# Attention scores regrouped into per-head half-array matmuls, with a new q layout in DRAM, a selector-based max guard, and a four-step unit schedule

A Trainium2 kernel in Tile, reviewed for correctness before it was run.

## The reference

~~~python
import jax, jax.numpy as jnp
from jax import lax
import numpy as np
D_MODEL = 1024
BATCH = 1
SEQ = 2048
DEPTH = 2
HEAD_DIM = 64
ATTN_W = D_MODEL // 2
N_Q_HEADS = ATTN_W // HEAD_DIM
N_KV_HEADS = N_Q_HEADS // 4
GQA_GROUP = N_Q_HEADS // N_KV_HEADS
KV_W = N_KV_HEADS * HEAD_DIM
CONV_W = D_MODEL // 4
CONV_HEADS = CONV_W // HEAD_DIM
CONV_K = 3
FFT_W = D_MODEL // 4
FFT_GROUP_DIM = 64
FFT_GROUPS = FFT_W // FFT_GROUP_DIM
MIX_W = ATTN_W + CONV_W + FFT_W
IN_SIZES = (ATTN_W, KV_W, KV_W, ATTN_W, CONV_W, CONV_W, CONV_W, CONV_W, FFT_W, FFT_W)
IN_W = sum(IN_SIZES)
GRID_W = 64
ROPE_THETA = 10000.0
ROPE_HALF = HEAD_DIM // 2
Q_BLOCK = 128
RMS_EPS = 1e-6
LN_EPS = 1e-5
DEEPNORM_ALPHA = (2 * DEPTH) ** 0.25
DEEPNORM_BETA = (8 * DEPTH) ** -0.25
ADA_SCALE = 0.1
kernel_name = "hybrid_parallel_heads_deepnorm_encoder"
def _layer_norm(x, eps):
    xf = x.astype(jnp.float32)
    mu = jnp.mean(xf, axis=-1, keepdims=True)
    xc = xf - mu
    var = jnp.mean(xc * xc, axis=-1, keepdims=True)
    return (xc * lax.rsqrt(var + eps)).astype(x.dtype)
def _rms_norm(x, gain):
    xf = x.astype(jnp.float32)
    y = xf * lax.rsqrt(jnp.mean(xf * xf, axis=-1, keepdims=True) + RMS_EPS)
    return (y * gain.astype(jnp.float32)).astype(x.dtype)
def _axial_angles(seq_len):
    rows = seq_len // GRID_W
    row_pos = jnp.repeat(jnp.arange(rows, dtype=jnp.float32), GRID_W)
    col_pos = jnp.tile(jnp.arange(GRID_W, dtype=jnp.float32), rows)
    inv_freq = 1.0 / (ROPE_THETA ** (jnp.arange(0, ROPE_HALF, 2, dtype=jnp.float32) / ROPE_HALF))
    return row_pos[:, None] * inv_freq, col_pos[:, None] * inv_freq
def _rope_half(x, ang):
    cos = jnp.cos(ang)[:, None, :].astype(x.dtype)
    sin = jnp.sin(ang)[:, None, :].astype(x.dtype)
    x1, x2 = jnp.split(x, 2, axis=-1)
    return jnp.concatenate([x1 * cos - x2 * sin, x2 * cos + x1 * sin], axis=-1)
def _axial_rope(x, row_ang, col_ang):
    xr, xc = jnp.split(x, 2, axis=-1)
    return jnp.concatenate([_rope_half(xr, row_ang), _rope_half(xc, col_ang)], axis=-1)
def _attention(q, k, v):
    b, s = q.shape[0], q.shape[1]
    nb = s // Q_BLOCK
    scale = HEAD_DIM ** -0.5
    qg = q.reshape(b, nb, Q_BLOCK, N_KV_HEADS, GQA_GROUP, HEAD_DIM).transpose(1, 0, 2, 3, 4, 5)
    def block(qb):
        scores = jnp.einsum('bqkgd,bskd->bkgqs', qb, k,
                            preferred_element_type=jnp.float32) * scale
        p = jax.nn.softmax(scores, axis=-1).astype(v.dtype)
        return jnp.einsum('bkgqs,bskd->bqkgd', p, v)
    o = lax.map(block, qg)
    return o.transpose(1, 0, 2, 3, 4, 5).reshape(b, s, ATTN_W)
def _short_conv(u, w):
    s = u.shape[1]
    pad = CONV_K // 2
    up = jnp.pad(u, ((0, 0), (pad, pad), (0, 0)))
    return sum(up[:, j:j + s, :] * w[j] for j in range(CONV_K))
def _fourier(u, f_mix):
    b, s = u.shape[0], u.shape[1]
    ug = u.reshape(b, s, FFT_GROUPS, FFT_GROUP_DIM).astype(jnp.float32)
    f = jnp.fft.fft2(ug, axes=(1, 3), norm='ortho').real.astype(u.dtype)
    f = jnp.einsum('bsgc,gcd->bsgd', f, f_mix)
    return f.reshape(b, s, FFT_W)
def _split_indices():
    return np.cumsum(np.array(IN_SIZES))[:-1].tolist()
def setup_inputs(seed: int = 0) -> dict:
    key = jax.random.key(seed)
    ks = jax.random.split(key, 12)
    f32 = jnp.float32
    x = jax.random.normal(ks[0], (BATCH, SEQ, D_MODEL), f32)
    c = jax.random.normal(ks[1], (BATCH, D_MODEL), f32)
    w_ada = jax.random.normal(ks[2], (DEPTH, D_MODEL, 3 * D_MODEL), f32) * (D_MODEL ** -0.5) * ADA_SCALE
    b_ada = jax.random.normal(ks[3], (DEPTH, 3 * D_MODEL), f32) * 0.01
    w_in = jax.random.normal(ks[4], (DEPTH, D_MODEL, IN_W), f32) * (D_MODEL ** -0.5)
    q_gain = 1.0 + 0.05 * jax.random.normal(ks[5], (DEPTH, HEAD_DIM), f32)
    k_gain = 1.0 + 0.05 * jax.random.normal(ks[6], (DEPTH, HEAD_DIM), f32)
    conv_w = jax.random.normal(ks[7], (DEPTH, CONV_K, CONV_W), f32) * (CONV_K ** -0.5)
    f_mix = jax.random.normal(ks[8], (DEPTH, FFT_GROUPS, FFT_GROUP_DIM, FFT_GROUP_DIM), f32) * (FFT_GROUP_DIM ** -0.5)
    w_out = jax.random.normal(ks[9], (DEPTH, MIX_W, D_MODEL), f32) * (MIX_W ** -0.5) * DEEPNORM_BETA
    ln_g = 1.0 + 0.05 * jax.random.normal(ks[10], (DEPTH, D_MODEL), f32)
    ln_b = 0.01 * jax.random.normal(ks[11], (DEPTH, D_MODEL), f32)
    return {"x": x, "c": c, "w_ada": w_ada, "b_ada": b_ada, "w_in": w_in,
            "q_gain": q_gain, "k_gain": k_gain, "conv_w": conv_w, "f_mix": f_mix,
            "w_out": w_out, "ln_g": ln_g, "ln_b": ln_b}
def reference(x, c, w_ada, b_ada, w_in, q_gain, k_gain, conv_w, f_mix, w_out, ln_g, ln_b):
    b, s, _ = x.shape
    row_ang, col_ang = _axial_angles(s)
    split_idx = _split_indices()
    for l in range(DEPTH):
        mod = c @ w_ada[l] + b_ada[l]
        shift, scale, gate = jnp.split(mod, 3, axis=-1)
        h = _layer_norm(x, LN_EPS) * (1.0 + scale[:, None, :]) + shift[:, None, :]
        proj = h @ w_in[l]
        q, k, v, g_a, cu, cb, cc, g_c, fu, g_f = jnp.split(proj, split_idx, axis=-1)
        q = _axial_rope(_rms_norm(q.reshape(b, s, N_Q_HEADS, HEAD_DIM), q_gain[l]), row_ang, col_ang)
        k = _axial_rope(_rms_norm(k.reshape(b, s, N_KV_HEADS, HEAD_DIM), k_gain[l]), row_ang, col_ang)
        v = v.reshape(b, s, N_KV_HEADS, HEAD_DIM)
        y_attn = _attention(q, k, v) * jax.nn.silu(g_a)
        y_conv = cb * _short_conv(cc * cu, conv_w[l]) * jax.nn.silu(g_c)
        y_four = _fourier(fu, f_mix[l]) * jax.nn.silu(g_f)
        y = jnp.concatenate([y_attn, y_conv, y_four], axis=-1) @ w_out[l]
        x = _layer_norm(DEEPNORM_ALPHA * x + (1.0 + gate[:, None, :]) * y, LN_EPS) * ln_g[l] + ln_b[l]
    return x
_drawn_inputs = setup_inputs
def setup_inputs(seed=0):
    import zlib
    import numpy as np
    out = dict(_drawn_inputs(seed))
    spreads = {}
    factors = {'b_ada': 8.0, 'q_gain': 8.0, 'k_gain': 8.0, 'ln_b': 3.952}
    for name, (base, spread) in spreads.items():
        noise = np.random.default_rng([zlib.crc32(name.encode()), seed]).standard_normal(out[name].shape)
        drawn = base * np.exp(spread * noise) if base else spread * noise
        out[name] = __import__('jax').numpy.asarray(drawn.astype(out[name].dtype))
    for name, factor in factors.items():
        out[name] = (out[name] * factor).astype(out[name].dtype)
    return out
~~~

## The kernel before

This version passed the check below.

Parts that the change does not touch are left out, as marked.

~~~python
import numpy as np
import concourse.bass as bass
import concourse.tile as tile
from concourse import mybir
from concourse.masks import make_identity
F32 = mybir.dt.float32
F32R = mybir.dt.float32r
AF = mybir.ActivationFunctionType
ALU = mybir.AluOpType
AX = mybir.AxisListType
P = 128
D = 1024
S = 2048
DEPTH = 2
NB = D // P
HD = 64
CH = 512
NCH = S // CH
NKT = S // P
NPAIR = 4
ALPHA = (2 * DEPTH) ** 0.25
LN_EPS = 1e-5
RMS_EPS = 1e-6
HALF_CH = NCH // 2
COL_Q0, COL_Q1, COL_KV = 0, 256, 512
COL_GA0, COL_GA1 = 768, 1024
COL_CU, COL_CB, COL_CC, COL_GC = 1280, 1536, 1792, 2048
COL_FU, COL_GF = 2304, 2560
def pairs(t):
    return t.rearrange("p (n two) -> p n two", two=2)
class Trunk:
    def __init__(self, tc, ctx, args):
# ... lines 33 to 38 left out
        pool = lambda name, **kw: ctx.enter_context(tc.tile_pool(name=name, bufs=1, **kw))
        self.sb = pool("sb")
        self.ps = pool("ps", space=bass.MemoryType.PSUM)
        self.dr = pool("dr", space=bass.MemoryType.DRAM)
    BUFS = dict(H=32, KK=16, V=4, WR=5, WH=4, WL=4, TAB=8, XA=4, HS=3, EV=5, QS=4)
    PBUFS = dict(A=7, C=1)
    def t(self, tag, shape, dt=F32, bufs=None):
        self.n += 1
        return self.sb.tile(shape, dt, tag=tag, name=f"{tag}_{self.n}", bufs=bufs or self.BUFS[tag])
    def p(self, tag, shape=(P, CH)):
        self.n += 1
        return self.ps.tile(list(shape), F32, tag=tag, name=f"ps{tag}_{self.n}", bufs=self.PBUFS[tag])
    def const(self, name, shape, dt=F32):
        return self.sb.tile(shape, dt, tag=name, name=name, bufs=1)
    def dram(self, name, shape):
        return self.dr.tile(shape, F32, tag=name, name=name, bufs=1)
    def small(self, tag, shape, dt=F32, bufs=4):
        self.n += 1
        return self.sb.tile(shape, dt, tag=tag, name=f"{tag}_{self.n}", bufs=bufs)
    def setup(self):
        nc = self.nc
        eye = self.t("HS", [P, P])
        make_identity(nc, eye)
        self.identr = self.const("identr", [P, P], F32R)
        nc.vector.tensor_copy(self.identr, eye)
        self.ident = self.identr.bitcast(F32)
        self.mhalf = self.const("mhalf", [P, 8])
        nc.gpsimd.memset(self.mhalf, -0.5)
        self.ones = self.const("ones", [P, 32])
        nc.gpsimd.memset(self.ones, 1.0)
        self.zero = self.const("zero", [P, 4])
        nc.gpsimd.memset(self.zero, 0.0)
        alt = self.const("alt", [P, 2])
        nc.gpsimd.memset(alt[:, 0:1], 1.0)
        nc.gpsimd.memset(alt[:, 1:2], -1.0)
        self.alt = alt.unsqueeze(1).to_broadcast([P, CH // 2, 2])
        self.cT = self.const("cT", [P, NB])
        nc.sync.dma_start(self.cT, self.c[0].rearrange("(b p) -> p b", p=P))
        self.crep = self.t("TAB", [P, NB, 32])
        nc.vector.tensor_copy(self.crep, self.cT.unsqueeze(2).to_broadcast([P, NB, 32]))
        self.q1 = [[self.dram(f"q1_{c}_{g}", [P, 2, 2, CH]) for g in range(2)] for c in range(NCH)]
        self.ga = [[self.dram(f"ga{b}_{c}", [P, CH]) for c in range(NCH)] for b in range(4)]
        self.gf = [[self.dram(f"gf{b}_{c}", [P, CH]) for c in range(NCH)] for b in range(2)]
        self.us = [[self.dram(f"us{b}_{c}", [P, CH]) for c in range(HALF_CH)] for b in range(2)]
# ... lines 83 to 90 left out
        self.bg = []
        self.gq = []
        self.beside = []
        self.later = []
        self.fu_u = {}
        self.sp2 = {}
        self.x1 = [self.dram(f"x1_{s}", [P, D]) for s in range(NKT)]
    def rsqrt(self, out, var, scale, eps, n):
        nc = self.nc
        nc.gpsimd.tensor_scalar(out, var, scale, eps, ALU.mult, ALU.add)
        nc.gpsimd.tensor_tensor(out, out, self.mhalf[:, 0:n], ALU.pow)
    def split(self, hi, lo, src, lo_eng=None, act=False):
        nc = self.nc
        if act:
            nc.scalar.activation(hi, src, AF.Copy)
        else:
            nc.vector.tensor_copy(hi, src)
        (lo_eng or nc.vector).tensor_tensor(lo, src, hi.bitcast(F32), ALU.subtract)
    def mod_start(self, l):
        nc = self.nc
        self.mods[l] = mod = self.small("mod", [P, 3 * NB], bufs=2)
        nc.sync.dma_start(mod, self.b_ada[l].rearrange("(b p) -> p b", p=P))
        nc.vector.tensor_scalar(mod[:, NB:], mod[:, NB:], 1.0, None, ALU.add)
    def mod_first(self, g, tag="H"):
        nc = self.nc
        ps = self.p("A", (P, P))
        for b in range(NB):
            w = self.t(tag, [P, CH])
            nc.sync.dma_start(w, self.w_ada[0, b * P:(b + 1) * P, g * CH:(g + 1) * CH])
            for j in range(4):
                nc.tensor.matmul(ps[32 * j:32 * j + 32, :], self.crep[:, b, :], w[:, j * P:(j + 1) * P],
                                 start=(b == 0), stop=(b == NB - 1))
        self.mod_add(0, g, ps)
# ... lines 124 to 155 left out
    def step(self):
        for g in self.beside:
            next(g, None)
    def row_stats(self, mv, halves, pin=False):
        nc = self.nc
        st = self.small("bst", [P, 2, 6])
# ... lines 162 to 166 left out
    X1_TAGS = ("KK", "KK", "H", "H")
    def h_norm(self, l, ch, tags=("XA",) * 4, pin=False):
        nc = self.nc
        xs = []
# ... lines 171 to 190 left out
    LO_POOL = ()
    H_ACT = (1, 3, 5, 7)
    W_ACT = (True, True)
# ... lines 194 to 236 left out
    LATER = 2
    LATE_STEPS = 2
    HB = (0, 2, 4, 6)
    def tok_group(self, l, col, nperm, hs, half, fn, w=None, late=iter(())):
# ... lines 241 to 262 left out
        if col != COL_KV:
            while self.later:
                self.later.pop(0)()
    def chan_group(self, l, col, hs, half, fn, by_chunk=False, also=(None, (), 0), w=None, chunks=range(HALF_CH)):
        nc = self.nc
        wh, wl = w or self.load_w(l, col, 0)
# ... lines 269 to 299 left out
    def rope_tables(self, l, half):
        nc = self.nc
        cos = self.t("HS", [P, 8, HD])
        sin = self.t("HS", [P, 8, HD])
        nc.sync.dma_start(cos, self.k_cos[:, half * 8:half * 8 + 8, :])
        nc.sync.dma_start(sin, self.k_sin[:, half * 8:half * 8 + 8, :])
        v = lambda t, j: t.rearrange("p s (j a i) -> p s j a i", j=2, a=2)[:, :, j]
        res = []
        for name, gain in (("gq", self.q_gain), ("gk", self.k_gain)):
            g = self.small(name, [P, HD], bufs=1)
            nc.sync.dma_start(g, gain[l].partition_broadcast(P))
            gp = g.rearrange("p (a j i) -> p j a i", a=2, j=2)
            cg = self.t("TAB", [P, 8, HD])
            sg = self.t("TAB", [P, 8, HD])
            for j in range(2):
                bc = lambda jj: gp[:, jj].unsqueeze(1).to_broadcast([P, 8, 2, 16])
                nc.vector.tensor_tensor(v(cg, j), v(cos, j), bc(j), ALU.mult)
                nc.vector.tensor_tensor(v(sg, j), v(sin, j), bc(1 - j), ALU.mult)
            res.append((cg, sg))
        return res
    ROPE_ADD = staticmethod(lambda nc: nc.vector)
    ROPE_MUL = staticmethod(lambda nc: nc.vector)
    W_LO = staticmethod(lambda nc: nc.vector)
    def norm_rope(self, dst, ps, nh, tabs, s8):
        nc = self.nc
        cg, sg = tabs
        W = nh * HD
        sq = self.t("QS", [P, 2, W])
        nc.scalar.activation(sq, ps, AF.Square)
        r = self.small("rq", [P, 2 * nh])
        nc.vector.tensor_reduce(out=r, in_=sq.rearrange("p s (h d) -> p (s h) d", d=HD), axis=AX.X, op=ALU.add)
        self.rsqrt(r, r, 1.0 / HD, RMS_EPS, 2 * nh)
        v4 = lambda t: t.rearrange("p s (h d) -> p s h d", d=HD)
        tb = lambda t: t[:, s8:s8 + 2, :].unsqueeze(2).to_broadcast([P, 2, nh, HD])
        nc.vector.tensor_tensor(v4(dst), v4(ps), tb(cg), ALU.mult)
        t2 = sq
        for j in range(2):
            o = slice(j * 32, j * 32 + 32)
            i = slice((1 - j) * 32, (1 - j) * 32 + 32)
            nc.vector.tensor_tensor(v4(t2)[:, :, :, o], v4(ps)[:, :, :, i],
                                    sg[:, s8:s8 + 2, o].unsqueeze(2).to_broadcast([P, 2, nh, 32]), ALU.mult)
        self.ROPE_ADD(nc).tensor_tensor(dst, dst, t2, ALU.add)
        d3 = dst.rearrange("p s (h d) -> p (s h) d", d=HD)
        self.ROPE_MUL(nc).tensor_tensor(d3, d3, r.unsqueeze(2).to_broadcast([P, 2 * nh, HD]), ALU.mult)
    def do_q(self, l, grp, tabs):
        def fn(ps, s0):
            qn = self.t("XA", [P, 2, 256])
            self.norm_rope(qn, ps, 4, tabs, s0 % 8)
            self.later.append(lambda: q_trans(s0 // 4, slice(s0 % 4 * P, s0 % 4 * P + 2 * P), qn))
        def q_trans(ch, sl, qn):
            nc = self.nc
            pt = self.p("C", (P, 2, 2, P))
            for r in range(2):
                for s2 in range(2):
                    nc.tensor.transpose(out=pt[:, r, s2, :], in_=qn[:, s2, r * P:(r + 1) * P], identity=self.ident)
            hi = self.t("EV", [P, 2, 2 * P], F32R)
            lo = self.t("EV", [P, 2, 2 * P], F32R)
            self.split(hi, lo, pt.rearrange("p r s n -> p r (s n)"), act=True)
            for h in range(2):
                r, o = slice(h * HD, (h + 1) * HD), slice((1 - h) * HD, (2 - h) * HD)
                nc.sync.dma_start(self.q1[ch][grp][r, :, h, sl], hi.bitcast(F32)[r])
                nc.sync.dma_start(self.q1[ch][grp][o, :, h, sl], lo.bitcast(F32)[r])
        return fn
    def do_kv(self, l, tabs):
        def fn(ps, s0):
            nc = self.nc
            ch, s = s0 // 4, s0 % 4
            if s == 0:
                self.V[ch] = self.t("V", [P, 4, P])
                for kv in range(2):
                    self.kk1[kv][ch] = self.t("KK", [P, CH], F32R)
                    self.kk2[kv][ch] = self.t("KK", [P, CH], F32R)
            nc.scalar.activation(self.V[ch][:, s:s + 2, :], ps[:, :, P:], AF.Copy)
            kn = self.t("QS", [P, 2, P])
            self.norm_rope(kn, ps[:, :, 0:P], 2, tabs, s0 % 8)
            kh = self.t("EV", [P, 2, 2, P], F32R)
            kl = self.t("TAB", [P, 2, 2, 2 * HD], F32R)
            khf = kh.bitcast(F32)
            k4 = kn.rearrange("p s (h d) -> p s h d", d=HD)
            nc.vector.tensor_copy(kh[:, :, :, 0:HD], k4)
            nc.vector.tensor_copy(kh[:, :, :, HD:], k4)
            nc.vector.tensor_tensor(kl[:, :, :, HD:], k4, khf[:, :, :, 0:HD], ALU.subtract)
            kl3 = kl.rearrange("p a b d -> p (a b) d")
            nc.vector.tensor_copy(kl3[:, :, 0:1], self.ones[:, 0:4].unsqueeze(2))
            nc.vector.tensor_copy(kl3[:, :, 1:HD], self.zero.unsqueeze(2).to_broadcast([P, 4, HD - 1]))
            self.later.append(lambda: k_trans(ch, slice(s * P, s * P + 2 * P), kh, kl))
        def k_trans(ch, sl, kh, kl):
            nc = self.nc
            for tag, src, dst in (("C", kh, self.kk1), ("A", kl, self.kk2)):
                pt = self.p(tag, (P, 2, 2, P))
                for kv in range(2):
                    for s2 in range(2):
                        nc.tensor.transpose(out=pt.bitcast(F32R)[:, kv, s2, :], in_=src[:, s2, kv, :], identity=self.identr)
                for kv in range(2):
                    nc.scalar.activation(dst[kv][ch][:, sl], pt[:, kv].rearrange("p a b -> p (a b)"), AF.Copy)
        return fn
    def spill(self, dst, func):
        def fn(ps, ct, ch):
# ... lines 398 to 400 left out
            nc.sync.dma_start(dst[ct][ch], e)
        return fn
    def conv_groups(self, l, hs, half):
        nc = self.nc
        if half == 0:
            self.cw = self.small("cw", [P, 2, 3], bufs=2)
            for ct in range(2):
                nc.sync.dma_start(self.cw[:, ct, :], self.conv_w[l, :, ct * P:(ct + 1) * P].rearrange("k p -> p k"))
            self.cedge = self.small("cedge", [P, 2, 3], bufs=2)
        cw, edge = self.cw, self.cedge
        w = lambda ct, k: cw[:, ct, k:k + 1]
# ... lines 412 to 415 left out
        def cc(ps, ct, ch):
            mm = m[ct, ch]
            nc.vector.tensor_tensor(mm, ps, mm, ALU.mult)
            t[ct, ch] = tt = self.t("QS", [P, CH])
            nc.vector.tensor_scalar(tt, mm, w(ct, 1), None, ALU.mult)
            stt = nc.vector.scalar_tensor_tensor
            stt(tt[:, 1:], mm[:, 0:CH - 1], w(ct, 0), tt[:, 1:], ALU.mult, ALU.add)
            stt(tt[:, 0:CH - 1], mm[:, 1:], w(ct, 2), tt[:, 0:CH - 1], ALU.mult, ALU.add)
            if ch % HALF_CH:
                pm, pt = m[ct, ch - 1], t[ct, ch - 1]
                stt(tt[:, 0:1], pm[:, CH - 1:CH], w(ct, 0), tt[:, 0:1], ALU.mult, ALU.add)
                stt(pt[:, CH - 1:CH], mm[:, 0:1], w(ct, 2), pt[:, CH - 1:CH], ALU.mult, ALU.add)
            elif ch:
                stt(tt[:, 0:1], edge[:, ct, 0:1], w(ct, 0), tt[:, 0:1], ALU.mult, ALU.add)
                fix = self.small("cfix", [P, 1])
                stt(fix, mm[:, 0:1], w(ct, 2), edge[:, ct, 1:2], ALU.mult, ALU.add)
                nc.vector.tensor_tensor(fix, fix, edge[:, ct, 2:3], ALU.mult)
                nc.sync.dma_start(self.yc[ct][ch - 1][:, CH - 1:CH], fix)
            if ch == HALF_CH - 1:
# ... lines 435 to 454 left out
    def in_proj(self, l, h0, h1, late, pre, w_fu):
        self.V = [None] * NCH
        self.kk1 = [[None] * NCH for _ in range(2)]
        self.kk2 = [[None] * NCH for _ in range(2)]
        for half in range(2):
            if half:
# ... lines 461 to 464 left out
            (tq, tk), w = pre
            fu = self.fold(l) if half else self.spill(self.us, AF.Copy)
            self.tok_group(l, COL_KV, P, hs, half, self.do_kv(l, tk), w, late)
            if l == half == 0:
                self.chan_group(l, COL_FU, hs, half, fu, w=w_fu, chunks=(1,))
                self.beside.append(self.mod_steps([(0, 4), (0, 5)] + [(1, g) for g in range(4)]))
            elif half == 0:
                self.beside = [self.mod_steps([(1, 4), (1, 5)])]
            self.tok_group(l, COL_Q0, 256, hs, half, self.do_q(l, 0, tq))
# ... lines 474 to 479 left out
            if half == 0:
                if l == 0:
                    self.beside.append(self.dft_steps())
                self.chan_group(l, COL_GF, hs, half, self.spill(self.gf, AF.Silu))
                self.chan_group(l, COL_GA0, hs, half, self.spill(self.ga[0:2], AF.Silu))
                xs2 = self.h_norm(l, HALF_CH, pin=True)
                xs3 = self.h_norm(l, HALF_CH + 1, ("KK",) * 4)
                h0 = [], []
                trans = self.h_trans_steps(l, xs2, *h0)
                self.chan_group(l, COL_GA1, hs, half, self.spill(self.ga[2:4], AF.Silu), by_chunk=True,
                                also=(trans, self.HB, 2))
                for _ in trans:
                    pass
            else:
                self.cm = self.fourier_mix_mats(l)
                pre = self.first_unit(l)
                self.chan_group(l, COL_GF, hs, half, self.spill(self.gf, AF.Silu), also=(pre, (7,), 0))
                self.chan_group(l, COL_GA0, hs, half, self.spill(self.ga[0:2], AF.Silu), also=(pre, (3, 7), 0))
                self.chan_group(l, COL_GA1, hs, half, self.spill(self.ga[2:4], AF.Silu), also=(pre, (3, 7), 0))
                for _ in pre:
                    pass
    def fourier_mix_mats(self, l):
        nc = self.nc
        cm = [[self.small(f"cm{k}{b}", [P, P], bufs=1) for b in range(2)] for k in range(2)]
        for b in range(2):
            fm = self.small("fm", [P, HD], bufs=2)
            nc.sync.dma_start(fm, self.f_mix[l, 2 * b:2 * b + 2].rearrange("g c d -> (g c) d"))
            for k in range(2):
                if b == 0:
                    ct = self.t("HS", [P, P])
                    nc.sync.dma_start(ct, self.k_cdft[k])
                    self.cd = getattr(self, "cd", {})
                    self.cd[k] = ct
                ps = self.p("A", (P, HD))
                nc.tensor.matmul(ps, self.cd[k], fm, start=True, stop=True)
                nc.vector.memset(cm[k][b], 0.0)
                nc.vector.tensor_copy(cm[k][b][0:HD, 0:HD], ps[0:HD, :])
                nc.vector.tensor_copy(cm[k][b][HD:, HD:], ps[HD:, :])
        return cm
    def fold_load(self, b):
        self.fu_u[b] = []
        for c in range(HALF_CH):
            ut = self.t("EV", [P, CH])
            self.nc.sync.dma_start(ut, self.us[b][c])
            self.fu_u[b].append(ut)
    def fold(self, l):
        nc = self.nc
# ... lines 527 to 529 left out
        def fn(ps, b, ch):
            u0, u1 = self.fu_u[b]
            if ch == HALF_CH:
                E1, O1 = self.t("QS", [P, CH]), self.t("QS", [P, CH])
                u20 = self.small("u20", [P, 1], bufs=2)
                tt(E1[:, 1:], u1[:, 1:], rev(ps), ALU.add)
                tt(O1[:, 1:], u1[:, 1:], rev(ps), ALU.subtract)
                nc.vector.tensor_copy(u20, ps[:, 0:1])
                held[b] = E1, O1, u20
                return
            E1, O1, u20 = held.pop(b)
            E0, O0 = self.t("QS", [P, CH]), self.t("QS", [P, CH])
            tt(E0[:, 1:], u0[:, 1:], rev(ps), ALU.add)
            tt(O0[:, 1:], u0[:, 1:], rev(ps), ALU.subtract)
            tt(E1[:, 0:1], u1[:, 0:1], ps[:, 0:1], ALU.add)
            tt(O1[:, 0:1], u1[:, 0:1], ps[:, 0:1], ALU.subtract)
            f0, f1 = self.t("EV", [P, CH]), self.t("EV", [P, CH])
            tt(f0[:, 1:], E0[:, 1:], rev(E1), ALU.add)
            tt(f1[:, 1:], O0[:, 1:], rev(O1), ALU.subtract)
            tt(E0[:, 1:], E0[:, 1:], rev(E1), ALU.subtract)
            tt(O0[:, 1:], O0[:, 1:], rev(O1), ALU.add)
            tt(f0[:, 0:1], u0[:, 0:1], u20, ALU.add)
            nc.vector.memset(f1[:, 0:1], 0.0)
            tt(E0[:, 0:1], u0[:, 0:1], u20, ALU.subtract)
            nc.vector.tensor_copy(O0[:, 0:1], O1[:, 0:1])
            if b == 0:
                self.fold_load(1)
            for k, f in enumerate((f0, f1, E0, O0)):
                nc.sync.dma_start(self.fd[b][k], f)
            sp2 = self.sp2[b] = self.small(f"sp2{b}", [P, 2], bufs=1)
            nc.vector.tensor_copy(sp2[:, 0:1], E1[:, 0:1])
            tmp = self.t("HS", [P, CH])
# ... lines 562 to 565 left out
    def fourier(self, l):
# ... lines 567 to 591 left out
        for k in range(4):
            par, q = divmod(k, 2)
            A = []
# ... lines 595 to 607 left out
            for b in range(2):
                if k == 0:
                    pp = self.p("A", (P, 2))
                    nc.tensor.matmul(pp, cm[0][b], self.sp2[b], start=True, stop=True)
                    so[b] = self.small(f"so{b}", [P, 2], bufs=1)
                    nc.vector.tensor_copy(so[b], pp)
                ah, al = A[b]
                acc = self.p("A")
                for s in range(4):
                    th, tl = tabs[s]
                    nc.tensor.matmul(acc, ah[:, s, :], th, start=(s == 0), stop=False)
                    nc.tensor.matmul(acc, ah[:, s, :], tl, start=False, stop=False)
                    nc.tensor.matmul(acc, al[:, s, :], th, start=False, stop=(s == 3))
                if q == 0:
                    yv[b] = self.t("H", [P, CH])
                    if par == 0:
                        nc.vector.scalar_tensor_tensor(pairs(yv[b]), self.alt, so[b][:, 0:1], pairs(acc), ALU.mult, ALU.add)
                    else:
                        nc.scalar.activation(yv[b], acc, AF.Copy)
                else:
                    for i in range(2):
                        j0 = 256 * i
                        tt(y[b][i][:, par:CH:2], yv[b][:, j0:j0 + 256], acc[:, j0:j0 + 256], ALU.add)
                    for ja, jb in self.mirror_runs(par, 1 - par, CH):
                        c, o = divmod(S - 2 * ja - par, CH)
                        end = o - 2 * (jb - ja)
                        tt(y[b][c][:, o:(end if end >= 0 else None):-2], yv[b][:, ja:jb], acc[:, ja:jb], ALU.subtract)
                    if par == 0:
                        nc.vector.tensor_copy(y[b][2][:, 0:1], so[b][:, 1:2])
                if b and k < 3:
                    tabs = tables(k + 1)
                yield
        gs = []
        for b in range(2):
            for c in range(NCH):
                g = self.t("H", [P, CH])
                nc.sync.dma_start(g, self.gf[b][c])
                gs.append((b, c, g))
        yield
        yield
        for b, c, g in gs:
            nc.gpsimd.tensor_tensor(y[b][c], y[b][c], g, ALU.mult)
            nc.sync.dma_start(self.yf[b][c], y[b][c])
            yield
    @staticmethod
    def mirror_runs(par, ja, jb):
        runs = []
        j = ja
        while j < jb:
            c = (S - 2 * j - par) // CH
            k = j
            while k < jb and (S - 2 * k - par) // CH == c:
                k += 1
            runs.append((j, k))
            j = k
        return runs
    LEAD = 6
    BATCHES = ((0, 1, 2), (3, 4, 5), (6, 7), (8, 9, 10), (11, 12, 13), (14, 15))
    NBT = len(BATCHES)
    def q_load(self, u):
        src = self.q1[u["ch"]][u["pr"] // 2][:, u["pr"] % 2]
        u["qq1"] = [self.t("TAB", [P, CH], F32R) for _ in range(2)]
        for h in range(2):
            self.nc.sync.dma_start(u["qq1"][h].bitcast(F32), src[:, h, :])
        u["qq2"], u["mx"] = [], [self.small("mx", [P, 4, 4]) for _ in range(2)]
        u["nm"] = self.small("nm", [P, 2, 4], F32R, bufs=3)
    def q_copy(self, u, h):
        src = self.q1[u["ch"]][u["pr"] // 2][:, u["pr"] % 2, h, :]
        q2 = self.t("QS", [P, CH], F32R)
        for r in ([slice(0, P)] if h else [slice(0, HD), slice(HD, P)]):
            dr = r if h else slice(HD - r.start, P - r.start)
            self.nc.sync.dma_start(q2.bitcast(F32)[dr], src[r])
        u["qq2"].append(q2)
    def row_max(self, u, i):
        nc = self.nc
        s, kc = i // 4, i % 4
        pss = [self.p("A") for _ in range(2)]
        for h in range(2):
            r = slice(h * HD, (h + 1) * HD)
            nc.tensor.matmul(pss[h], u["qq1"][h][r, s * P:(s + 1) * P], self.kk1[u["kv"]][kc][r], start=True, stop=True)
        def reduce():
            for h in range(2):
                nc.vector.tensor_reduce(out=u["mx"][h][:, s, kc:kc + 1], in_=pss[h], axis=AX.X, op=ALU.max)
            if i == 15:
                for h in range(2):
                    nc.vector.tensor_reduce(out=u["nm"][:, h, :], in_=u["mx"][h], axis=AX.X, op=ALU.max, negate=True)
                self.gq.append(u)
        return reduce
    def guard_row(self, u):
        nc = self.nc
        ps = self.p("A", (8, P))
        nc.tensor.transpose(out=ps.bitcast(F32R), in_=u["nm"].rearrange("p h s -> p (h s)"), identity=self.identr)
        nt = self.t("HS", [8, P], F32R)
        nc.vector.tensor_copy(nt, ps)
        for h in range(2):
            nc.sync.dma_start(u["qq2"][h].bitcast(F32)[0:1, :], nt.bitcast(F32)[4 * h:4 * h + 4, :])
    def max_before(self, i):
        for ui, u in enumerate(self.units):
            o = i - 16 * ui
            if o == -6:
                self.q_load(u)
            elif o in (8, 10):
                self.q_copy(u, o // 2 - 4)
    def max_pairs(self, pairs):
        while self.gq:
            self.guard_row(self.gq.pop(0))
        todo = [self.row_max(self.units[j // 16], j % 16) for j in pairs if 0 <= j < 16 * len(self.units)]
        for reduce in todo:
            reduce()
    def first_unit(self, l):
        self.units = [dict(ch=ch, pr=pr, kv=pr // 2) for ch in range(NCH) for pr in range(NPAIR)]
        for i in range(-6, NKT + self.LEAD, 2):
            self.max_before(i)
            self.max_before(i + 1)
            self.max_pairs((i, i + 1))
            yield
    def background(self):
        while self.bg:
            try:
                next(self.bg[0])
                return
            except StopIteration:
                self.bg.pop(0)
    DVE_KT = (0, 3, 8, 11), range(NKT)
    def scores(self, u, kt):
        nc = self.nc
        kv = u["kv"]
        if kt == 0:
            u["P"], u["acc"], u["pend"] = {}, {"p": None, "d": None}, {"p": [], "d": []}
        u["P"][kt] = pt = self.t("WL" if kt % 2 else "XA", [P, 2, CH])
        ks = slice((kt % 4) * P, (kt % 4 + 1) * P)
        for h in range(2):
            ps = self.p("A")
            nc.tensor.matmul(ps, self.kk1[kv][kt // 4][:, ks], u["qq1"][h], start=True, stop=False)
            nc.tensor.matmul(ps, self.kk2[kv][kt // 4][:, ks], u["qq2"][h], start=False, stop=True)
            nc.scalar.activation(pt[:, h, :], ps, AF.Exp, scale=HD ** -0.5)
    def weigh(self, u, kt):
        nc = self.nc
        kv = u["kv"]
        if kt == 0:
            u["pv"] = self.p("C")
        v = self.V[kt // 4][:, kt % 4, kv * HD:(kv + 1) * HD]
        pt = u["P"].pop(kt)
        for h in range(2):
            nc.tensor.matmul(u["pv"][h * HD:(h + 1) * HD, :], v, pt[:, h, :], start=(kt == 0), stop=(kt == NKT - 1))
        w = "d" if kt in self.DVE_KT[u is self.units[-1]] else "p"
        eng = nc.vector if w == "d" else nc.gpsimd
        acc, pend = u["acc"], u["pend"]
        if acc[w] is None:
            pend[w].append(pt)
            if len(pend[w]) == 2:
                acc[w] = self.t("WH", [P, 2, CH])
                eng.tensor_tensor(acc[w], pend[w][0], pend[w][1], ALU.add)
        else:
            eng.tensor_tensor(acc[w], acc[w], pt, ALU.add)
    def sums(self, u):
        nc = self.nc
        sm = self.p("A", (P, 256))
        accs = [a for a in u["acc"].values() if a is not None]
        for a in accs:
            for i in range(4):
                nc.tensor.matmul(sm[32 * i:32 * i + 32, :], self.ones,
                                 a[:, i // 2, 256 * (i % 2):256 * (i % 2) + 256], start=a is accs[0], stop=a is accs[-1])
        row = self.t("EV", [P, 256])
        nc.scalar.activation(row, sm, AF.Copy)
        d = self.rs_dram[(u["ch"] * NPAIR + u["pr"]) % 2]
        nc.sync.dma_start(d.rearrange("(i n) -> i n", i=4), row[0:P:32, :])
        u["rc"] = self.small("rc", [P, 8], bufs=2)
        nc.sync.dma_start(u["rc"], d.rearrange("(p n) -> p n", p=P))
    def finish(self, u, k):
        nc = self.nc
        if k == 0:
            u["y"] = self.t("EV", [P, CH])
            nc.vector.tensor_tensor(u["y"], u["pv"], u["ga"], ALU.mult)
        elif k == 3:
            nc.vector.reciprocal(out=u["rc"], in_=u["rc"])
            d = self.rc_dram[(u["ch"] * NPAIR + u["pr"]) % 2]
            nc.sync.dma_start(d.rearrange("(p n) -> p n", p=P), u["rc"])
            u["sm"] = self.t("HS", [P, CH])
            for h in range(2):
                nc.sync.dma_start(u["sm"][h * HD:(h + 1) * HD, :], d[h * CH:(h + 1) * CH].partition_broadcast(HD))
        elif k == 4:
            nc.vector.tensor_tensor(u["y"], u["y"], u["sm"], ALU.mult)
        elif k == 5:
            hi = self.t("H", [P, CH], F32R)
            lo = self.t("H", [P, CH], F32R)
            self.split(hi, lo, u["y"], act=True)
            self.yat[u["pr"], u["ch"]] = [hi, lo]
    def attention(self, l):
        self.yat = {}
        n = len(self.units)
        for g in range((n + 1) * self.NBT):
            ui, b = divmod(g, self.NBT)
            u = self.units[ui] if ui < n else None
            tiles = self.BATCHES[b]
            pairs = [NKT * (ui + 1) + self.LEAD + kt for kt in tiles]
            for j in pairs:
                self.max_before(j)
            if ui and b == 2:
                self.sums(self.units[ui - 1])
            if ui == n - 1 and b == 0:
                self.wout_consts(l)
                self.bg.append(self.wout_early(l))
            self.background()
            if u:
                for kt in tiles:
                    self.scores(u, kt)
            self.max_pairs(pairs)
            if 0 < g <= n * self.NBT:
                v, c = divmod(g - 1, self.NBT)
                for kt in self.BATCHES[c]:
                    self.weigh(self.units[v], kt)
            if u and b == 4:
                u["ga"] = self.t("EV", [P, CH])
                self.nc.sync.dma_start(u["ga"], self.ga[u["pr"]][u["ch"]])
            if ui:
                self.finish(self.units[ui - 1], b)
    def wout_consts(self, l):
        nc = self.nc
        self.g1 = [self.t("TAB", [P, CH]) for _ in range(2)]
        for n in range(2):
            nc.sync.dma_start(self.g1[n], self.gd[l][n * CH:(n + 1) * CH].partition_broadcast(P))
        self.wo = {}
    def wout_block(self, l, b, n):
        nc = self.nc
        raw = self.t("WR", [P, CH])
        nc.sync.dma_start(raw, self.w_out[l, b * P:(b + 1) * P, n * CH:(n + 1) * CH])
        nc.vector.tensor_tensor(raw, raw, self.g1[n], ALU.mult)
        if n == 0 and b < 4:
            hi = self.t("KK", [P, CH], F32R)
            lo = self.t("KK", [P, CH], F32R)
        elif n == 0:
            hi = self.t("KK", [P, CH], F32R)
            lo = self.t("V", [P, CH], F32R)
        else:
            pair = self.t("WH" if b < 4 else "WL", [P, 2, CH], F32R)
            hi, lo = pair[:, 0], pair[:, 1]
        self.split(hi, lo, raw, act=n == 1)
        self.wo[b, n] = (hi, lo)
    def wout_early(self, l):
        for b in range(4):
            self.wout_block(l, b, 0)
            yield
    EARLY = (1, 3)
    def out_proj(self, l):
        nc = self.nc
        lnp = {}
        for nm, src in (("g", self.ln_g), ("b", self.ln_b)):
            for n in range(2):
                t = self.t("TAB", [P, CH])
                nc.sync.dma_start(t, src[l, n * CH:(n + 1) * CH].partition_broadcast(P))
                lnp[nm, n] = t
        for b in range(4, NB):
            self.wout_block(l, b, 0)
# ... lines 862 to 865 left out
        tail = []
        def finish(si, xt, mv, rs):
            nc.vector.tensor_scalar(xt, xt, mv[:, 0:1], rs, ALU.subtract, ALU.mult)
            for m in range(2):
                xm = xt[:, m * CH:(m + 1) * CH]
                nc.vector.tensor_tensor(xm, xm, lnp["g", m], ALU.mult)
                nc.gpsimd.tensor_tensor(xm, xm, lnp["b", m], ALU.add)
            nc.sync.dma_start(self.out[0, si * P:(si + 1) * P, :] if l == DEPTH - 1 else self.x1[si], xt)
        for ch in range(NCH):
            ys = [self.yat[r, ch] for r in range(4)]
            for src in (self.yc, self.yf):
                for b in range(2):
                    raw = self.t("WR", [P, CH])
                    nc.sync.dma_start(raw, src[b][ch])
                    hi = self.t("EV", [P, CH], F32R)
                    lo = self.t("QS", [P, CH], F32R)
# ... lines 882 to 887 left out
            for s in range(4):
# ... lines 889 to 891 left out
                xts.append(xt)
            def term(ps, s, b, n, first, last):
                sl = slice(s * P, (s + 1) * P)
                yh, yl = ys[b]
# ... lines 896 to 972 left out
def shape_constants():
# ... lines 974 to 976 left out
    col = np.tile(np.arange(HD, dtype=f32), rows)
# ... lines 978 to 1005 left out
_INS = ["x", "c", "w_ada", "b_ada", "w_in", "q_gain", "k_gain", "conv_w", "f_mix", "w_out", "ln_g", "ln_b"]
_CONSTS = ["k_cos", "k_sin", "k_dft", "k_cdft"]
_OUTS = [((1, S, D), "float32")]
def kernel(**inputs):
# ... lines 1010 to 1014 left out
    for name in _INS + _CONSTS:
        a = np.ascontiguousarray(consts[name] if name in consts else inputs[name])
        arrays[f"in_{name}"] = a
        args.append(nc.dram_tensor(f"in_{name}", a.shape, mybir.dt.from_np(a.dtype), kind="ExternalInput").ap())
    for i, (shape, dtype) in enumerate(_OUTS):
        args.append(nc.dram_tensor(f"out_{i}", shape, mybir.dt.from_np(np.dtype(dtype)), kind="ExternalOutput").ap())
# ... lines 1021 to 1025 left out
~~~

## The change

The score matmuls are split so that each head contracts over its own 64 rows. The two heads can then run side by side in different row groups of the array. The q scratch stores the high and low parts as whole tiles, and a constant selector adds the row-max guard from one extra tile instead of from rows packed into `kk2`. The unit schedule becomes four batches of four key tiles with scores and row-max work interleaved. The GpSimd sums move next to the exponentials, and each unit's last step moves into the following unit.

~~~diff
--- before.py
+++ after.py
@@ -65,10 +65,14 @@
         self.mhalf = self.const("mhalf", [P, 8])
         nc.gpsimd.memset(self.mhalf, -0.5)
         self.ones = self.const("ones", [P, 32])
         nc.gpsimd.memset(self.ones, 1.0)
-        self.zero = self.const("zero", [P, 4])
-        nc.gpsimd.memset(self.zero, 0.0)
+        sel = self.t("HS", [P, P])
+        nc.gpsimd.memset(sel, 0.0)
+        for h in range(2):
+            nc.gpsimd.memset(sel[h * HD:h * HD + 1, :], 1.0)
+        self.sel = self.const("sel", [P, P], F32R)
+        nc.vector.tensor_copy(self.sel, sel)
         alt = self.const("alt", [P, 2])
         nc.gpsimd.memset(alt[:, 0:1], 1.0)
         nc.gpsimd.memset(alt[:, 1:2], -1.0)
         self.alt = alt.unsqueeze(1).to_broadcast([P, CH // 2, 2])
@@ -354,12 +358,10 @@
                     nc.tensor.transpose(out=pt[:, r, s2, :], in_=qn[:, s2, r * P:(r + 1) * P], identity=self.ident)
             hi = self.t("EV", [P, 2, 2 * P], F32R)
             lo = self.t("EV", [P, 2, 2 * P], F32R)
             self.split(hi, lo, pt.rearrange("p r s n -> p r (s n)"), act=True)
-            for h in range(2):
-                r, o = slice(h * HD, (h + 1) * HD), slice((1 - h) * HD, (2 - h) * HD)
-                nc.sync.dma_start(self.q1[ch][grp][r, :, h, sl], hi.bitcast(F32)[r])
-                nc.sync.dma_start(self.q1[ch][grp][o, :, h, sl], lo.bitcast(F32)[r])
+            for j, t in enumerate((hi, lo)):
+                nc.sync.dma_start(self.q1[ch][grp][:, :, j, sl], t.bitcast(F32))
         return fn
     def do_kv(self, l, tabs):
         def fn(ps, s0):
             nc = self.nc
@@ -377,12 +379,10 @@
             khf = kh.bitcast(F32)
             k4 = kn.rearrange("p s (h d) -> p s h d", d=HD)
             nc.vector.tensor_copy(kh[:, :, :, 0:HD], k4)
             nc.vector.tensor_copy(kh[:, :, :, HD:], k4)
-            nc.vector.tensor_tensor(kl[:, :, :, HD:], k4, khf[:, :, :, 0:HD], ALU.subtract)
-            kl3 = kl.rearrange("p a b d -> p (a b) d")
-            nc.vector.tensor_copy(kl3[:, :, 0:1], self.ones[:, 0:4].unsqueeze(2))
-            nc.vector.tensor_copy(kl3[:, :, 1:HD], self.zero.unsqueeze(2).to_broadcast([P, 4, HD - 1]))
+            for j in range(2):
+                nc.vector.tensor_tensor(kl[:, :, :, j * HD:(j + 1) * HD], k4, khf[:, :, :, 0:HD], ALU.subtract)
             self.later.append(lambda: k_trans(ch, slice(s * P, s * P + 2 * P), kh, kl))
         def k_trans(ch, sl, kh, kl):
             nc = self.nc
             for tag, src, dst in (("C", kh, self.kk1), ("A", kl, self.kk2)):
@@ -501,9 +501,9 @@
     def fourier_mix_mats(self, l):
         nc = self.nc
         cm = [[self.small(f"cm{k}{b}", [P, P], bufs=1) for b in range(2)] for k in range(2)]
         for b in range(2):
-            fm = self.small("fm", [P, HD], bufs=2)
+            fm = self.small("fm", [P, HD], bufs=1)
             nc.sync.dma_start(fm, self.f_mix[l, 2 * b:2 * b + 2].rearrange("g c d -> (g c) d"))
             for k in range(2):
                 if b == 0:
                     ct = self.t("HS", [P, P])
@@ -660,88 +660,93 @@
                 k += 1
             runs.append((j, k))
             j = k
         return runs
-    LEAD = 6
-    BATCHES = ((0, 1, 2), (3, 4, 5), (6, 7), (8, 9, 10), (11, 12, 13), (14, 15))
-    NBT = len(BATCHES)
+    LEAD = 8
+    ORDER = "SSMSMSMM"
+    BATCH = len(ORDER) // 2
+    NBT = NKT // BATCH
     def q_load(self, u):
         src = self.q1[u["ch"]][u["pr"] // 2][:, u["pr"] % 2]
-        u["qq1"] = [self.t("TAB", [P, CH], F32R) for _ in range(2)]
-        for h in range(2):
-            self.nc.sync.dma_start(u["qq1"][h].bitcast(F32), src[:, h, :])
-        u["qq2"], u["mx"] = [], [self.small("mx", [P, 4, 4]) for _ in range(2)]
+        u["q"] = [self.t("TAB", [P, CH], F32R) for _ in range(2)]
+        for j in range(2):
+            self.nc.sync.dma_start(u["q"][j].bitcast(F32), src[:, j, :])
+        u["mx"] = [self.small("mx", [P, 4, 4]) for _ in range(2)]
         u["nm"] = self.small("nm", [P, 2, 4], F32R, bufs=3)
-    def q_copy(self, u, h):
-        src = self.q1[u["ch"]][u["pr"] // 2][:, u["pr"] % 2, h, :]
-        q2 = self.t("QS", [P, CH], F32R)
-        for r in ([slice(0, P)] if h else [slice(0, HD), slice(HD, P)]):
-            dr = r if h else slice(HD - r.start, P - r.start)
-            self.nc.sync.dma_start(q2.bitcast(F32)[dr], src[r])
-        u["qq2"].append(q2)
+    def guard_load(self, u):
+        u["g"] = self.t("QS", [P, CH], F32R)
+        self.nc.sync.dma_start(u["g"].bitcast(F32), self.q1[u["ch"]][u["pr"] // 2][:, u["pr"] % 2, 0, :])
     def row_max(self, u, i):
         nc = self.nc
         s, kc = i // 4, i % 4
         pss = [self.p("A") for _ in range(2)]
         for h in range(2):
             r = slice(h * HD, (h + 1) * HD)
-            nc.tensor.matmul(pss[h], u["qq1"][h][r, s * P:(s + 1) * P], self.kk1[u["kv"]][kc][r], start=True, stop=True)
-        def reduce():
+            nc.tensor.matmul(pss[h], u["q"][0][r, s * P:(s + 1) * P], self.kk1[u["kv"]][kc][r], start=True, stop=True)
+        for h in range(2):
+            nc.vector.tensor_reduce(out=u["mx"][h][:, s, kc:kc + 1], in_=pss[h], axis=AX.X, op=ALU.max)
+        if i == 15:
             for h in range(2):
-                nc.vector.tensor_reduce(out=u["mx"][h][:, s, kc:kc + 1], in_=pss[h], axis=AX.X, op=ALU.max)
-            if i == 15:
-                for h in range(2):
-                    nc.vector.tensor_reduce(out=u["nm"][:, h, :], in_=u["mx"][h], axis=AX.X, op=ALU.max, negate=True)
-                self.gq.append(u)
-        return reduce
+                nc.vector.tensor_reduce(out=u["nm"][:, h, :], in_=u["mx"][h], axis=AX.X, op=ALU.max, negate=True)
+            self.gq.append([u, 2])
     def guard_row(self, u):
         nc = self.nc
         ps = self.p("A", (8, P))
         nc.tensor.transpose(out=ps.bitcast(F32R), in_=u["nm"].rearrange("p h s -> p (h s)"), identity=self.identr)
         nt = self.t("HS", [8, P], F32R)
         nc.vector.tensor_copy(nt, ps)
         for h in range(2):
-            nc.sync.dma_start(u["qq2"][h].bitcast(F32)[0:1, :], nt.bitcast(F32)[4 * h:4 * h + 4, :])
+            nc.sync.dma_start(u["g"].bitcast(F32)[h * HD:h * HD + 1, :], nt.bitcast(F32)[4 * h:4 * h + 4, :])
     def max_before(self, i):
         for ui, u in enumerate(self.units):
             o = i - 16 * ui
             if o == -6:
                 self.q_load(u)
-            elif o in (8, 10):
-                self.q_copy(u, o // 2 - 4)
+            elif o == 8:
+                self.guard_load(u)
     def max_pairs(self, pairs):
-        while self.gq:
-            self.guard_row(self.gq.pop(0))
-        todo = [self.row_max(self.units[j // 16], j % 16) for j in pairs if 0 <= j < 16 * len(self.units)]
-        for reduce in todo:
-            reduce()
+        for j in pairs:
+            if 0 <= j < 16 * len(self.units):
+                self.row_max(self.units[j // 16], j % 16)
     def first_unit(self, l):
         self.units = [dict(ch=ch, pr=pr, kv=pr // 2) for ch in range(NCH) for pr in range(NPAIR)]
         for i in range(-6, NKT + self.LEAD, 2):
             self.max_before(i)
             self.max_before(i + 1)
+            self.guard_rows()
             self.max_pairs((i, i + 1))
             yield
+    def guard_rows(self):
+        for e in list(self.gq):
+            e[1] -= 1
+            if not e[1]:
+                self.guard_row(e[0])
+                self.gq.remove(e)
     def background(self):
         while self.bg:
             try:
                 next(self.bg[0])
                 return
             except StopIteration:
                 self.bg.pop(0)
-    DVE_KT = (0, 3, 8, 11), range(NKT)
+    DVE_KT = (3, 7, 11, 15), range(NKT)
     def scores(self, u, kt):
         nc = self.nc
         kv = u["kv"]
         if kt == 0:
             u["P"], u["acc"], u["pend"] = {}, {"p": None, "d": None}, {"p": [], "d": []}
         u["P"][kt] = pt = self.t("WL" if kt % 2 else "XA", [P, 2, CH])
         ks = slice((kt % 4) * P, (kt % 4 + 1) * P)
+        k1, k2, (q1, q2) = self.kk1[kv][kt // 4][:, ks], self.kk2[kv][kt // 4][:, ks], u["q"]
+        pss = [self.p("A") for _ in range(2)]
+        terms = (k1, q1), (k1, q2), (k2, q1), (self.sel, u["g"])
+        for i, (k, q) in enumerate(terms):
+            for h in range(2):
+                r = slice(h * HD, (h + 1) * HD)
+                nc.tensor.matmul(pss[h], k[r], q[r], start=i == 0, stop=i == len(terms) - 1)
         for h in range(2):
-            ps = self.p("A")
-            nc.tensor.matmul(ps, self.kk1[kv][kt // 4][:, ks], u["qq1"][h], start=True, stop=False)
-            nc.tensor.matmul(ps, self.kk2[kv][kt // 4][:, ks], u["qq2"][h], start=False, stop=True)
-            nc.scalar.activation(pt[:, h, :], ps, AF.Exp, scale=HD ** -0.5)
+            nc.scalar.activation(pt[:, h, :], pss[h], AF.Exp, scale=HD ** -0.5)
+        self.add(u, kt, pt, "p")
     def weigh(self, u, kt):
         nc = self.nc
         kv = u["kv"]
         if kt == 0:
@@ -749,10 +754,13 @@
         v = self.V[kt // 4][:, kt % 4, kv * HD:(kv + 1) * HD]
         pt = u["P"].pop(kt)
         for h in range(2):
             nc.tensor.matmul(u["pv"][h * HD:(h + 1) * HD, :], v, pt[:, h, :], start=(kt == 0), stop=(kt == NKT - 1))
-        w = "d" if kt in self.DVE_KT[u is self.units[-1]] else "p"
-        eng = nc.vector if w == "d" else nc.gpsimd
+        self.add(u, kt, pt, "d")
+    def add(self, u, kt, pt, w):
+        if (kt in self.DVE_KT[u is self.units[-1]]) != (w == "d"):
+            return
+        eng = self.nc.vector if w == "d" else self.nc.gpsimd
         acc, pend = u["acc"], u["pend"]
         if acc[w] is None:
             pend[w].append(pt)
             if len(pend[w]) == 2:
@@ -778,51 +786,56 @@
         nc = self.nc
         if k == 0:
             u["y"] = self.t("EV", [P, CH])
             nc.vector.tensor_tensor(u["y"], u["pv"], u["ga"], ALU.mult)
-        elif k == 3:
+        elif k == 2:
             nc.vector.reciprocal(out=u["rc"], in_=u["rc"])
             d = self.rc_dram[(u["ch"] * NPAIR + u["pr"]) % 2]
             nc.sync.dma_start(d.rearrange("(p n) -> p n", p=P), u["rc"])
             u["sm"] = self.t("HS", [P, CH])
             for h in range(2):
                 nc.sync.dma_start(u["sm"][h * HD:(h + 1) * HD, :], d[h * CH:(h + 1) * CH].partition_broadcast(HD))
+        elif k == 3:
+            nc.vector.tensor_tensor(u["y"], u["y"], u["sm"], ALU.mult)
         elif k == 4:
-            nc.vector.tensor_tensor(u["y"], u["y"], u["sm"], ALU.mult)
-        elif k == 5:
             hi = self.t("H", [P, CH], F32R)
             lo = self.t("H", [P, CH], F32R)
             self.split(hi, lo, u["y"], act=True)
             self.yat[u["pr"], u["ch"]] = [hi, lo]
     def attention(self, l):
         self.yat = {}
         n = len(self.units)
-        for g in range((n + 1) * self.NBT):
+        for g in range((n + 2) * self.NBT):
             ui, b = divmod(g, self.NBT)
             u = self.units[ui] if ui < n else None
-            tiles = self.BATCHES[b]
-            pairs = [NKT * (ui + 1) + self.LEAD + kt for kt in tiles]
-            for j in pairs:
-                self.max_before(j)
-            if ui and b == 2:
+            first = self.BATCH * b
+            pair = NKT * (ui + 1) + self.LEAD + first
+            for j in range(self.BATCH):
+                self.max_before(pair + j)
+            if 0 < ui <= n and b == 2:
                 self.sums(self.units[ui - 1])
+            self.guard_rows()
             if ui == n - 1 and b == 0:
                 self.wout_consts(l)
                 self.bg.append(self.wout_early(l))
             self.background()
-            if u:
-                for kt in tiles:
-                    self.scores(u, kt)
-            self.max_pairs(pairs)
+            at = {"S": 0, "M": 0}
+            for c in self.ORDER:
+                if c == "M":
+                    self.max_pairs((pair + at[c],))
+                elif u:
+                    self.scores(u, first + at[c])
+                at[c] += 1
             if 0 < g <= n * self.NBT:
                 v, c = divmod(g - 1, self.NBT)
-                for kt in self.BATCHES[c]:
-                    self.weigh(self.units[v], kt)
-            if u and b == 4:
+                for j in range(self.BATCH):
+                    self.weigh(self.units[v], self.BATCH * c + j)
+            if u and b == 2:
                 u["ga"] = self.t("EV", [P, CH])
                 self.nc.sync.dma_start(u["ga"], self.ga[u["pr"]][u["ch"]])
-            if ui:
-                self.finish(self.units[ui - 1], b)
+            for back in (1, 2):
+                if 0 <= ui - back < n:
+                    self.finish(self.units[ui - back], b + self.NBT * (back - 1))
     def wout_consts(self, l):
         nc = self.nc
         self.g1 = [self.t("TAB", [P, CH]) for _ in range(2)]
         for n in range(2):
~~~

## The check

The check is the build for the chip, then a run in the instruction-level simulator with its race detector on. The run must end, and the outputs must be finite and agree with the reference within bounds. The ways it can end:

A. it passes
B. a data race: two accesses to the same memory (SBUF, PSUM or DRAM) that nothing orders, a PSUM bank conflict among them
C. a semaphore race: a wait that different increments can meet, or an increment or clear that is not ordered with a wait and can change what the wait sees
D. deadlock or hang: instructions wait on each other for ever, whether the build finds the cycle, the simulator stops, or the run times out
E. NaN or inf turns up in an output or on the way
F. wrong values: finite, but they differ from the reference by more than the check allows
G. a read of memory that was never written or still holds another tile's data, or an access out of bounds
H. the build refuses the kernel: no space, an operand or instruction that the hardware rules do not allow, or a check of the builder such as low-precision accumulation
I. the chip stops the program with an error

## The review, before the run

**Score algebra.** `q1[..][:, :, j, sl]` now holds hi for j=0 and lo for j=1, with head h on rows 64h to 64h+63. `kk1` is [kh; kh]. `kk2` becomes [kl; kl], because both halves of `kl` are written by the `for j in range(2)` subtract.
- Over rows `r`, the four terms give kh·qhi + kh·qlo + kl·qhi + guard, the same sum as before.
- `sel` is one on rows 0 and 64 and zero elsewhere. `g` is fully loaded with finite qhi before rows 0 and 64 are overwritten, so no NaN arises from 0·x.
- Guard order holds: `nt[4h:4h+4]` is (h, s), which flattens to s·128+p and matches the columns of `g`.

**PSUM.** The heads use separate one-bank tiles `pss[0]` and `pss[1]`. Row groups 0–63 and 64–127 therefore never share a bank while both are open. `start` is set only at i=0 in each bank. F32R matmuls with K=64 at partition 64 already existed in `row_max`.

**Guard timing.** For unit ui+1:
- `guard_load` falls at (ui,0), since pair = 16(ui+1)+8.
- `row_max` 15 falls at (ui,1).
- The counter of 2 expires at (ui,3), and scores start at (ui+1,0).

In `first_unit`, row 15 is in trip i=14 and the guard is in trip i=18, inside the range ending at 22. Row maxima stop at 23 there and resume at 24 in `attention`. No index is lost.

**Probability tiles, the place deserving least trust.** XA and WL have four slots each.
- XA never needs more than four: two from the previous batch and two from the current one.
- WL is tighter, because `DVE_KT = (3, 7, 11, 15)` leaves pt3 in `pend` until `weigh(7)`.
- At (ui,2), pt9 takes the slot of pt1. pt11 then finds 3, 5, 7 and 9 live, and the weighs of 5 and 7 come later in the code.
- A slot is claimed at the first write, so only the Exp for pt11 waits.
- `weigh(4)` and `weigh(5)` need only pt4, pt5 and the already open `pv`. They take no A bank and do not depend on pt11, so they can be scheduled first and free pt5. This is a stall, not a cycle.
- The last unit adds pt0 and pt1 inside one batch and has no such carry.

**Other slots.**
- TAB: three units at two tiles each is 6 of 8. At ui=15 it is 2 plus two `g1`.
- QS: two `g` tiles, down from four.
- WH: p and d of the old unit plus p of the new one is three. The new d comes after `sums`, except in the last unit, which has no p, so four is enough.
- EV: y(x-2), ga(x-1) and y(x-1) make three at (x,0).
- HS: `sm` and `nt`.
- C: `pv` is released by `finish` k=0 at (ui,0), before the next `weigh(0)` at (ui,1).
- KK: `wout_early` takes eight tiles at ui=15, and the kv=0 tiles are free after unit 13.

**H and the background.** Fourier steps per unit fall from six to four, while `yat` takes two H tiles per unit. When `gs` is loaded, y and g need 16, which leaves room for eight finished units, up to about g=40. The visible code has eight matmul steps. The hidden load steps would have to be many to reach that. After `wout_early` is queued, 12 calls remain, as before.

**Accumulation and drain.** The test in `add` sends each kt to exactly one engine, including the all-DVE last unit. `sums` at (ui,2) follows the last `weigh` at (ui,0). `finish` reaches k=4 through `back` = 2, and `(n + 2) * NBT` covers the last unit.

**Ordering of memory.** `q1`, `g`, `rs_dram` and `rc_dram` are written and read through tracked tiles in program order. The overwrite of `g` follows its load, as the old `qq2[1]` did.

**Space.** `sel` costs 512 bytes per partition. Dropping `zero` and one `fm` buffer returns about 272–288. The visible large tags come to about 202 KiB, against the roughly 208 KiB usable that the Trainium skill's SBUF page gives. The visible small tiles are near 5 KiB, so the fit is close but plausible. With one `fm` buffer, the second load simply waits for two matmuls. The removed `zero` has a shape specific to the deleted `kl` fill.

Chances: A 0.78, B 0.03, C 0.01, D 0.08, E 0.01, F 0.03, G 0.01, H 0.04, I 0.01.

Forecast: A.

## The result

The version passed the check. It also gave the right result on a Trainium2 chip.

## Why

**The score sum is unchanged.** The old code contracted 128 rows with the low part of `q` packed into the opposite half. The new loop runs four 64-row terms, `(k1, q1), (k1, q2), (k2, q1), (self.sel, u["g"])`. This works because both operands now carry the same layout in each half.
- `q_trans` stores whole tiles with `self.q1[ch][grp][:, :, j, sl]`.
- `kl` is filled in both halves by `for j in range(2)`.

If the old fill of `kl` had stayed, head 0 would have contracted ones and zeros instead of the low part. Its scores would lose kl·qhi and gain a per-query constant that the softmax cancels: a finite loss of precision, whose size was not run.

**The guard row.** `sel` is zero except on rows 0 and 64, so in each half the 63 other rows of `g` are multiplied by zero and would matter only if they held NaN or inf. `guard_load` fills all 128 rows of `g` first, and `guard_row` then overwrites rows 0 and 64 of the same tile, so the tile's tracked accesses order the two. Without the full load, the matmul would read rows of `g` that nothing wrote: bytes of an earlier tile, which the simulator refuses, or NaN (not run).

**Guard timing.** For unit ui+1, row maximum 15 is issued at (ui,1), since `pair` is 16(ui+1)+12 there. The entry `[u, 2]` is counted down at (ui,2) and (ui,3), and `guard_row` then precedes `scores` at (ui+1,0). For unit 0 the trips i=16 and i=18 of `first_unit` do the same. Its range ends with row maximum 23, and `attention` starts at 24. A countdown of 4 would have placed the guard at (ui+1,1), after that unit's first four score tiles (not run).

**PSUM.** Each head has its own one-bank tile from `pss = [self.p("A") for _ in range(2)]`, and `start=i == 0` opens each bank once. The Trainium skill's PSUM page says that different row tiles must not write one bank and quadrant together, and that a mistaken `first_mm` loses partial sums silently. Each head's [128, 512] fp32 output fills a whole 2 KiB bank, so the two heads share none.

**WL, the tightest slots.** At (ui,2) pt3, pt5, pt7 and pt9 hold all four. The Exp for pt11 comes first in code. The `weigh(5)` that frees pt5 comes later in the same trip. The waiter therefore stands before the releasing instruction.

No cycle follows, even in plain code order on each engine:
- The stalled score tile holds two A banks.
- The two row maxima after it take at most four more, so six of seven are used.
- TensorE then reaches `weigh(5)`, which needs neither pt11 nor another A bank.

With three WL slots pt9 would already wait here, and so would pt7 in the trip before and, after the first unit, pt3 in the trip before that. Tiles 9, 10 and 11 could then hold six A banks if their Exps stay in order. The next row maximum would find one bank free before `weigh(5)`, so its second matmul would wait for the first reduction to release that bank. That version was not run.

**The tail.** `sums` at (ui,2) creates `rc` before `finish` uses it at k=2 in the same trip. The last unit's k=4 falls at ui=n+1, which `(n + 2) * self.NBT` includes. With the old n+1, its `yat` entry would be missing when `out_proj` reads `self.yat[r, ch]` (not run).

**Not settled.** The pass shows that the build found space and no slot deadlock, but not how long the pt11 stall lasts. The step count of the background work and the total of small tiles depend partly on lines left out.

## On a chip

A simulator pass leaves open whether the two row groups really run side by side; the collision that the Trainium skill's PSUM page describes for row tiles needs one shared bank. Here the version also gave the right result on a Trainium2 chip, which supports the separate tiles in `pss`; nothing shown says whether the new schedule is faster.

## The review in hindsight

The forecast was right. The steps that decided it were the term-by-term match of the new 64-row contraction with the old packed one, the trip count for the guard, and the placing of pt11 against `weigh(5)`.

One closing was thinner than it should have been. The review said that `weigh(4)` and `weigh(5)` "take no A bank and do not depend on pt11, so they can be scheduled first". That leans on reordering and passes over the two row maxima that stand between the stalled score tile and `weigh` in `ORDER`, which do take A banks. Counting two stalled banks plus four gives six of `PBUFS` A=7, which answers it for the printed code without any reordering. The allowance for the background steps rested on lines left out and was marked as such.

## What to carry to other kernels

When a matmul is split into row groups, check each half of every operand for the layout that the old full-height contraction hid, and give each row group its own PSUM bank. When a selector of zeros and ones picks one row, check that every row it multiplies by zero has been written with finite values. When a schedule changes, find the tile that must wait for a slot released later in the code, and count the PSUM banks its stall holds up to the releasing instruction.
